# A change to a kernel

A Trainium2 kernel in raw Bass. Each change is traced through the code before it is run; then its result is given, and at the end why.

## The inputs

From the reference program:

~~~python
D_MODEL = 1024
BATCH = 1
SEQ = 512
DEPTH = 2
DEC_BATCH = 1
DEC_SEQ = 64
PAST_LEN = 128
CHUNK = 64
N_PAR_LAYERS = (DEPTH + 1) // 2
N_GM_LAYERS = DEPTH // 2
POOL_WINDOWS = (2, 4, 8, 16)
POOL_GROUPS = 4
POOL_GROUP_DIM = D_MODEL // 8
POOL_WIDTH = POOL_GROUPS * POOL_GROUP_DIM
POOL_STATE = max(POOL_WINDOWS) - 1
N_HEADS = 8
HEAD_DIM = D_MODEL // 16
N_KV_HEADS = 4
Q_PER_KV = N_HEADS // N_KV_HEADS
ATT_WIDTH = N_HEADS * HEAD_DIM
N_IDX_HEADS = 8
IDX_DIM = 64
TOPK_MAX = 256
Q_BLOCK = 128
ROPE_THETA = 500000.0
MIX_WIDTH = POOL_WIDTH + ATT_WIDTH
GM_CHUNK = 128
GM_HALF = D_MODEL
GM_GROUPS = 8
GM_GROUP_DIM = GM_HALF // GM_GROUPS
N_EXPERT_GROUPS = 4
EXPERTS_PER_GROUP = 8
N_EXPERTS = N_EXPERT_GROUPS * EXPERTS_PER_GROUP
TOPK_IN_GROUP = 2
D_EXPERT = D_MODEL // 4
MOE_BLOCK = 128
RMS_EPS = 1e-6
LN_EPS = 1e-5
kernel_name = "hybrid_pool_dsa_gmlp_hmoe_stream_step"
~~~

The reference program's inputs, by name, type and shape:

~~~text
x_prompt: float32 [1, 512, 1024]
x_sample: float32 [1, 64, 1024]
cache_k: float32 [1, 1, 128, 4, 64]
cache_v: float32 [1, 1, 128, 4, 64]
cache_idx_k: float32 [1, 1, 128, 64]
state_pool: float32 [1, 1, 15, 512]
norm_mix: float32 [2, 1024]
norm_ffn: float32 [2, 1024]
norm_final: float32 [1024]
par_w_in: float32 [1, 1024, 2120]
par_pool_w: float32 [1, 4, 128, 128]
par_pool_scale: float32 [1, 512]
par_w_out: float32 [1, 1024, 1024]
gm_w_in: float32 [1, 1024, 2048]
gm_ln_g: float32 [1, 1024]
gm_ln_b: float32 [1, 1024]
gm_ws: float32 [1, 8, 128, 128]
gm_bs: float32 [1, 8, 128]
gm_w_out: float32 [1, 1024, 1024]
moe_router_group: float32 [2, 1024, 4]
moe_router_expert: float32 [2, 1024, 32]
moe_w_gate: float32 [2, 32, 1024, 256]
moe_w_up: float32 [2, 32, 1024, 256]
moe_w_down: float32 [2, 32, 256, 1024]
~~~

## The kernel

This version passes the check below. Parts that the changes do not touch are left out, as marked.

~~~python
from contextlib import ExitStack
import numpy as np
import concourse.bass as bass
from concourse import mybir
F32 = mybir.dt.float32
F32R = mybir.dt.float32r
BF16 = mybir.dt.bfloat16
I32 = mybir.dt.int32
U32 = mybir.dt.uint32
ALU = mybir.AluOpType
ACT = mybir.ActivationFunctionType
AX = mybir.AxisListType
P = 128
D = 1024
C = D // P
TP, TS = 512, 64
T = TP + TS
PAST = 128
# ... lines 19 to 30 left out
FE = 256
BLK = 64
PAIRS = NE * BLK // P
# ... lines 34 to 36 left out
STEPS = PAIRS + 1
KEPT = 22
AFTER = KEPT // 2 + 1
COLUMN = list(range(AFTER)) + [PAIRS] + list(range(AFTER, PAIRS))
# ... lines 41 to 55 left out
for _name, _w in [("ident", P), ("cos", NT * 8), ("sin", NT * 8), ("tri", P), ("upper", P), ("ones", P),
                  ("iota", P), ("egrp", NE), ("base", NE), ("pick", NE), ("over", NE), ("iotak", NE), ("kept", NE), ("rcnt", NG * 16),
# ... lines 58 to 61 left out
def constants():
# ... lines 63 to 82 left out
    put("over", (NE + e % 2 - 1) * BLK - e * BLK + BIG)
# ... lines 84 to 92 left out
def build(nc, a, out):
    es = ExitStack()
    with es:
        sb = lambda name, shape, dt=F32: es.enter_context(nc.sbuf_tensor(name, shape, dt))
        sem = lambda name: es.enter_context(nc.semaphore(name))
        ps = [es.enter_context(nc.psum_tensor(f"bank{i}", [P, 512], F32)) for i in range(8)]
# ... lines 99 to 151 left out
        wgu = [ring[:, 12288 * b:12288 * b + 8192].rearrange("p (e w c n) -> p e w c n", e=2, w=2, c=C) for b in range(2)]
        wgu.append(dw[:, :, :, :].rearrange("p e c n -> p (e c n)").rearrange("p (e w c n) -> p e w c n", e=2, w=2, c=C))
# ... lines 154 to 179 left out
        xT = mid[:, 2048:4096].rearrange("p (b c n) -> p b c n", b=2, c=C)
# ... lines 181 to 190 left out
        high = [rounded(f"dw_high{i}", [P, C, 512], ring_at + 4 * lo) for i, lo in enumerate((4608, 8704))] * 3
# ... lines 192 to 252 left out
        s_dup, s_rope, s_tt, s_te = sem("keys_doubled"), sem("roped"), sem("heads_turned"), sem("heads_copied")
        s_is, s_ie, s_ia, s_mb = sem("index_scores"), sem("index_relu"), sem("index_added"), sem("mask_made")
        s_m0, s_pz = sem("mask0_made"), sem("line_zeroed")
        s_s, s_sm, s_ex = sem("scores"), sem("scores_masked"), sem("exp_done")
        s_pr, s_ptp, s_pte = sem("probs"), sem("probs_turned"), sem("probsT_copied")
        s_pv, s_oe = sem("pv_done"), sem("heads_out")
        s_pc, s_dt = sem("pool_chain"), sem("pool_diff")
        s_ops = sem("dense_out_done")
        s_lz, s_lg, s_m, s_cnt, s_slot = sem("logits_zeroed"), sem("logits"), sem("choices"), sem("counts"), sem("slots")
        s_dc, s_bf = sem("vector_chain"), sem("bf16_consts")
        s_ovf, s_nrm4 = sem("overflow_table"), sem("gate_exp_in")
        s_ge, s_gat = sem("gate_exp"), sem("gates")
        s_tab, s_tabc = sem("slots_inverted"), sem("slot_tab_written")
        s_kvo, s_poo, s_gvo = sem("kv_out"), sem("pool_state_out"), sem("gm_v_out")
        s_wst, s_wsm, s_gps, s_gev = sem("ws_turned"), sem("ws_masked"), sem("gm_in_done"), sem("gelu_done")
        s_ln, s_mx, s_mxe, s_gu, s_gth, s_gtl = (sem("v_normed"), sem("mixed"), sem("mixed_copied"), sem("gated"),
                                                sem("gated_high"), sem("gated_low"))
        s_gbt = sem("mix_bias_loaded")
# ... lines 271 to 283 stand in the diff
        s_xt, s_xte, s_gud = sem("x_turned"), sem("xT_copied"), sem("gate_up_done")
        s_sg, s_hh, s_ht2 = sem("silu_done"), sem("hidden"), sem("hidden_turned")
        s_hte, s_dd, s_yea, s_yed = sem("hiddenT"), sem("down_done"), sem("y_by_act"), sem("y_by_dve")
        s_moe = [sem(f"moe_done{l}") for l in L2]
        s_cl = [sem(f"y_loaded{j}") for j in range(NT)]
        o_cry, o_fr = ([sem(f"{n}{l}") for l in L2] for n in ("ov_carried", "ov_rows_out"))
        s_ord, s_tabk = sem("expert_order"), sem("slot_tab_reordered")
        o_wgu, o_wd, o_xg, o_t, o_te, o_gu = ([sem(f"ov_{n}{l}") for l in L2] for n in
                                              ("gate_up_loaded", "down_loaded", "gathered", "turned", "xT", "gate_up"))
        o_sg, o_h, o_ht, o_hte, o_d, o_y, o_sc = ([sem(f"ov_{n}{l}") for l in L2] for n in
                                                  ("silu", "hidden", "hid_turned", "hiddenT", "down", "y", "scattered"))
        IDX_TILES = [1, 2, 3, 4]
        idx = lambda b, lo, hi: [("index", (b - 1) * NIH + h) for h in range(lo, hi)]
        tasks = [("proj", 0, 0), ("proj", 0, 1), ("turn", 0)] + [("proj", 0, j) for j in range(2, NT)]
        tasks += [("proj", 1, 0), ("proj", 1, 1), ("turn", 1), ("proj", 1, 2), ("turn", 2)] + idx(1, 0, 4)
        tasks += [("proj", 1, 3), ("turn", 3)] + idx(1, 4, 8) + [("proj", 1, 4), ("turn", 4), ("pool", 0), ("turn", 5)]
        tasks += [("pool", 1)] + idx(2, 0, 2) + [("pool", 2)] + idx(2, 2, 4) + [("pool", 3)] + idx(2, 4, 6)
        tasks += [("pool", 4)] + idx(2, 6, 8) + [("pool", 5)] + idx(3, 0, 2) + [("pool", 6)] + idx(3, 2, 4)
# ... lines 302 to 304 left out
        UNIT = {t: n for n, t in enumerate(t for t in tasks if t[0] not in ("turn", "index"))}
# ... lines 306 to 319 left out
        def _(sp):
            def dense(q):
# ... lines 322 to 325 left out
                elif q < 5:
                    lo = PW_ + order(q)
                    src = a["par_w_in"][0, :, lo:lo + QC].rearrange("(p c) n -> p c n", c=C)
                elif q < 7:
                    src = a["par_w_out"][0, :, (q - 5) * 512:(q - 4) * 512].rearrange("(c p) n -> p c n", c=C)
                elif q < 11:
                    lo = [1024, 1536, 0, 512][q - 7]
                    src = a["gm_w_in"][0, :, lo:lo + 512].rearrange("(p c) n -> p c n", c=C)
                else:
                    src = a["gm_w_out"][0, :, (q - 11) * 512:(q - 10) * 512].rearrange("(c p) n -> p c n", c=C)
                sp.dma_start(dw[:, q % 2, :, 0:src.shape[2]], src).then_inc(s_dw[q % 2], 16)
            def load_gain(n):
                src = [a["norm_mix"][0], a["norm_ffn"][0], a["norm_mix"][1], a["norm_ffn"][1], a["norm_final"]][n]
                if n:
                    sp.wait_ge(s_h, NT * n)
                sp.dma_start(gain[:, :], src.partition_broadcast(P)).then_inc(s_gain, 16)
            def load_router(l):
                if l:
# ... lines 344 to 354 stand in the diff
                                 .rearrange("e (p c) n -> p (e c) n", c=2)).then_inc(signal, 16)
            def store_rows(n, l, tiles=range(NT)):
                for j in tiles:
                    sp.wait_ge(s_h, NT * n + j + 1)
                    sp.dma_start(h_rows[l][T0[j]:T0[j] + ROWS[j], :], row(n, j)[0:ROWS[j], :]).then_inc(s_hst[j % 2], 16)
# ... lines 360 to 368 stand in the diff
                fill(3, 0, 1)
                for i in range(4, 8):
                    fill(i, i % 3, i - 2)
                with sp.Fori(4, AFTER // 2) as r:
                    fill(2 * r, 0, 2 * r - 1)
                    fill(2 * r + 1, 1, 2 * r)
                fill(AFTER, 0, AFTER - 1)
                for i in range(AFTER + 1, PAIRS):
                    fill(i, i % 2, i)
                if l == 0:
                    for q in (7, 8):
                        dense(q)
                sp.wait_ge(s_ovf, l + 1)
                npairs = sp.value_load(ovf[0:1, NOV + 1:NOV + 2], min_val=0, max_val=NOV // 2)
                with sp.If(npairs > 0):
# ... lines 384 to 394 stand in the diff
                with sp.Else():
# ... lines 396 to 402 stand in the diff
                    sp.dma_start(cb[0:ROWS[j], j], y_rows[l][2 * T0[j]:2 * (T0[j] + ROWS[j]), :]
                                 .rearrange("(p k) n -> p k n", k=2)).then_inc(s_cl[j], 16)
            sp.dma_start(x[:, 0, :], a["x_prompt"][0, 0:P, :]).then_inc(s_xl[0], 16)
            load_gain(0)
            sp.dma_start(con[:, :], a["con"]).then_inc(s_con, 16)
            sp.dma_start(x[:, 1, :], a["x_prompt"][0, P:2 * P, :]).then_inc(s_xl[1], 16)
            dense(0)
            for j in range(2, 4):
                sp.dma_start(x[:, j, :], a["x_prompt"][0, P * j:P * j + P, :]).then_inc(s_xl[j], 16)
            sp.dma_start(x[0:TS, 4, :], a["x_sample"][0]).then_inc(s_xl[4], 16)
            sp.dma_start(kic, a["cache_idx_k"][0, 0]).then_inc(s_cache, 16)
            sp.dma_start(ckr, a["cache_k"][0, 0].rearrange("s h d -> s (h d)")).then_inc(s_cache, 16)
            sp.dma_start(vc, a["cache_v"][0, 0].rearrange("s h d -> s (h d)")).then_inc(s_cache, 16)
            sp.dma_start(sp15[:, :], a["state_pool"][0, 0]).then_inc(s_cache, 16)
            dense(1)
            sp.dma_start(pscale[:, :], a["par_pool_scale"][0].rearrange("(g p) -> p g", p=P), allow_slow_non_contiguous=True).then_inc(s_small, 16)
            load_router(0)
            sp.wait_ge(s_ssq, NT)
            sp.dma_start(pw[:, :, :], a["par_pool_w"][0].rearrange("g c d -> c g d")).then_inc(s_pwl, 16)
            load_gain(1)
            for q in range(2, 5):
                dense(q)
            sp.wait_ge(s_pev, UNIT["state", 1] + 1)
            for k in range(2):
# ... lines 427 to 433 stand in the diff
            for o, lo, w in ((2, OK_, 256), (3, OV, 256), (4, OKI, 64)):
                dst = out[o][0, 0] if o == 4 else out[o][0, 0].rearrange("t h d -> t (h d)")
                sp.dma_start(dst.rearrange("(j p) n -> p j n", p=P), R[:, 0:4, lo:lo + w]).then_inc(s_kvo, 16)
                dst = out[o + 4][0, 0] if o == 4 else out[o + 4][0, 0].rearrange("t h d -> t (h d)")
                sp.dma_start(dst, R[0:TS, 4, lo:lo + w]).then_inc(s_kvo, 16)
            store_rows(1, 0, range(0, 3))
            sp.wait_ge(s_pv, NU)
            downs(0, (2, 3), wdn[1], s_wd[1])
            store_rows(1, 0, range(3, 4))
# ... lines 443 to 452 stand in the diff
            experts(0)
            combine(0)
            for b in range(2):
                sp.dma_start(*((lng, a["gm_ln_g"][0].partition_broadcast(P)) if b else
                               (lnb, a["gm_ln_b"][0].partition_broadcast(P)))).then_inc(s_gml, 16)
            sp.dma_start(wsr, a["gm_ws"][0].rearrange("g t s -> t g s")).then_inc(s_gml, 16)
            load_router(1)
            load_gain(3)
            dense(9)
            sp.wait_ge(s_wst, 1)
            sp.dma_start(gbT, a["gm_bs"][0].partition_broadcast(P)).then_inc(s_gbt, 16)
            dense(10)
            sp.wait_ge(s_ln, NT)
# ... lines 466 to 483 stand in the diff
            experts(1)
            combine(1)
            for j in range(NT):
                sp.wait_ge(s_h, 4 * NT + j + 1)
                dst = out[0][0, T0[j]:T0[j] + P, :] if j < 4 else out[1][0]
                sp.dma_start(dst, row(4, j)[0:ROWS[j], :]).then_inc(s_hst[j % 2], 16)
            sp.wait_ge(s_hst[0], 16 * 9)
            sp.wait_ge(s_hst[1], 16 * 6)
            sp.wait_ge(s_gvo, 16)
            sp.wait_ge(s_poo, 16 * 2)
        @block.gpsimd
        def _(pool):
            done = [0]
            def link(ins):
                done[0] += 1
                ins.then_inc(s_pc, 1)
                pool.wait_ge(s_pc, done[0])
# ... lines 501 to 510 left out
            for g in range(NG):
                src, w = line[:, g, :], 1
                for i in range(g + 1):
                    dst = (ta, tb)[i % 2]
                    w *= 2
                    link(pool.tensor_tensor(dst[:, w - 1:LINE], src[:, w - 1:LINE], src[:, w - 1 - w // 2:LINE - w // 2], ALU.add))
                    src = dst
                dst = (ta, tb)[(g + 1) % 2]
                pool.tensor_tensor(dst[:, XP0:XP0 + 16], src[:, XP0:XP0 + 16], c_("rcnt", NG)[:, g, :], ALU.mult)
                link(pool.tensor_scalar(dst[:, XP0 + 16:LINE], src[:, XP0 + 16:LINE], 1.0 / w, None, ALU.mult))
                pool.tensor_tensor(dT[:, g, 0:TP], dst[:, XP0:XP0 + TP], line[:, g, XP0:XP0 + TP], ALU.subtract)
                link(pool.tensor_tensor(dT[:, g, TP:T], dst[:, XS0:LINE], line[:, g, XS0:LINE], ALU.subtract))
                pool.nop().then_inc(s_dt, 1)
            def carry(signal, to, before):
                pool.wait_ge(signal, before)
                pool.tensor_tensor(cell[:, to:to + 1], cell[:, 4:5], cell[:, 5:6], ALU.add).then_inc(signal, 1)
            def gather(l, n, b, signal):
                pool.indirect_dma_start(xg[:, b, :], None, h_rows[l], bass.IndirectOffsetOnAxis(ap=tab[:, n, 0:1], axis=0),
                                        bounds_check=T - 1, oob_is_err=False).then_inc(signal, 16)
            def scatter(l, i, b):
                pool.wait_ge(s_yea, i + 1 + STEPS * l)
                pool.wait_ge(s_yed, i + 1 + STEPS * l)
                pool.indirect_dma_start(y_rows[l], bass.IndirectOffsetOnAxis(ap=tab[:, COLUMN[i], 1:2], axis=0), yb[:, b, :], None,
                                        bounds_check=2 * T - 1, oob_is_err=False).then_inc(s_sc[b], 16)
            def weights_low(q):
                for k in range(2):
                    pool.wait_ge(s_hi, 2 * (q - 7) + k + 1)
                    part = dw[:, q % 2, 4 * k:4 * k + 4, :]
                    pool.tensor_tensor(dwl[:, q % 2, 4 * k:4 * k + 4, :], part, high[q - 7][:, 4 * k:4 * k + 4, :].bitcast(F32),
                                       ALU.subtract).then_inc(s_lo, 1)
            def hT_low(j, written, before):
                pool.wait_ge(written, before + j + 1)
                cols = slice(T0[j], T0[j] + ROWS[j])
                pool.tensor_tensor(hTl[:, :, cols], hTf[:, :, cols], hTh[:, :, cols].bitcast(F32), ALU.subtract).then_inc(s_hl, 1)
            for l in range(2):
                pool.wait_ge(s_tabc, l + 1)
                for b in range(2):
                    pool.wait_ge(s_hst[b], 16 * ((3 - b) * (l + 1)))
                pool.wait_ge(s_tp, (2 * NT - 1) * (l + 1))
# ... lines 550 to 556 stand in the diff
                    if i + 2 <= STEPS:
                        pool.wait_ge(s_xt, i + 1 + STEPS * l)
                        if i + 2 < STEPS:
                            gather(l, COLUMN[i + 2], b, s_xg[b])
                        else:
                            gather(l, STEPS, b, o_xg[l])
                    scatter(l, i, b)
                pool.wait_ge(s_ovf, l + 1)
                npairs = pool.value_load(ovf[0:1, NOV + 1:NOV + 2], min_val=0, max_val=NOV // 2)
                with pool.If(npairs > 0):
                    pool.tensor_tensor(cell[:, 2 * l + 1:2 * l + 2], cell[:, 4:5], cell[:, 5:6], ALU.add).then_inc(o_cry[l], 1)
                    pool.wait_ge(s_sc[1], 16 * FILLED[1] * (l + 1))
                    pool.nop().then_inc(o_fr[l], 1)
                    with pool.Fori(0, npairs) as m:
                        pool.wait_ge(o_t[l], m + 1)
                        carry(o_cry[l], 2 * l + 1, 7 * m + 1)
                        pool.tensor_copy(gix[:, :], tab[:, bass.ds(m + STEPS + 1, 1), :].rearrange("p a v -> p (a v)")).then_inc(o_cry[l], 1)
                        carry(o_cry[l], 2 * l + 1, 7 * m + 3)
                        pool.indirect_dma_start(xg[:, 1, :], None, h_rows[l], bass.IndirectOffsetOnAxis(ap=gix[:, 0:1], axis=0),
# ... lines 576 to 578 left out
                        pool.tensor_copy(six[:, :], tab[:, bass.ds(m + STEPS, 1), :].rearrange("p a v -> p (a v)")).then_inc(o_cry[l], 1)
                        carry(o_cry[l], 2 * l + 1, 7 * m + 6)
                        pool.indirect_dma_start(y_rows[l], bass.IndirectOffsetOnAxis(ap=six[:, 1:2], axis=0), yb[:, 1, :], None,
# ... lines 582 to 585 left out
                        pool.nop().then_inc(o_fr[l], 1)
                with pool.Else():
                    pass
                for b in range(2):
                    pool.wait_ge(s_sc[b], 16 * FILLED[b] * (l + 1))
                pool.wait_ge(o_xg[l], 16)
                pool.nop().then_inc(s_moe[l], 1)
# ... lines 593 to 599 left out
        def _(act):
            def copy(dst, src, scale=1.0):
                return act.activation(dst, src, ACT.Copy, scale=scale)
            def split(q):
# ... lines 604 to 606 left out
                elif q > 8:
# ... lines 608 to 610 left out
            def turned(j, dsts, low=None, at=None):
                low = 2 * (j % 2) if low is None else low
                at = T0[j] if at is None else at
                for dst in dsts:
                    for k in range(2):
                        ins = copy(dst[:, 4 * k:4 * k + 4, at:at + ROWS[j]],
# ... lines 617 to 627 left out
            def hT_copy(n, j, low=None):
# ... lines 629 to 631 left out
                elif n == 2:
# ... lines 633 to 642 left out
            def norm(n):
# ... lines 644 to 647 left out
                for j in range(NT):
# ... lines 649 to 652 left out
                    elif j + 1 < NT:
# ... lines 654 to 659 left out
                    elif n < 4:
# ... lines 661 to 674 left out
            def heads_turned(j):
# ... lines 676 to 679 left out
                dst = kT[:, :, T0[j]:T0[j] + P] if j < 4 else kTs[:, :, PAST:PAST + TS]
                copy(dst, b1[:, :, 0:ROWS[j]]).then_inc(s_te, 1)
            for task in tasks:
                if task[0] == "proj":
                    proj_copy(task[1], task[2])
                elif task[0] == "pool":
# ... lines 686 to 694 left out
                elif task[0] == "state":
# ... lines 696 to 699 left out
                elif task[0] == "map":
# ... lines 701 to 711 left out
                elif task[0] == "turn":
# ... lines 713 to 723 left out
                    else:
                        j = i - 1
                        copy(qiT[:, :, T0[j]:T0[j] + ROWS[j]], b0[:, :, 0:ROWS[j]])
                        dst = kiT[:, T0[j]:T0[j] + P] if j < 4 else kiTs[:, PAST:PAST + TS]
                        copy(dst, b1[:, 0, 0:ROWS[j]]).then_inc(s_te, 1)
# ... lines 729 to 742 left out
            def probsT(u):
# ... lines 744 to 749 left out
                src, dst = (z.rearrange("p (c n) -> p c n", c=4) for z in (ps[u % 2][:, :], pT[:, u % 2, :]))
                if b < 4:
                    copy(dst[:, 0:b + 1, :], src[:, 0:b + 1, :]).then_inc(s_pte, 1)
                else:
                    copy(dst[:, 0, 0:TS], src[:, 0, 0:TS])
                    copy(dst[0:TS, 1, 0:TS], src[0:TS, 1, 0:TS]).then_inc(s_pte, 1)
# ... lines 756 to 761 left out
            for g in range(NP2):
# ... lines 763 to 772 left out
                if g >= 8:
# ... lines 774 to 776 left out
                    elif g % 4 == 2:
# ... lines 778 to 785 left out
            def experts(l):
# ... lines 787 to 789 left out
                def turned(i, b, first=False, halves=2):
                    act.wait_ge(s_xt, i + 1 + STEPS * l)
                    if not first:
                        act.wait_ge(s_gud, i - 1 + STEPS * l)
                    for k in range(halves):
                        ins = copy(xT[:, b, 4 * k:4 * k + 4, :], ps[k][:, :].rearrange("p (c t) -> p c t", c=4))
                    ins.then_inc(s_xte, 1)
                def rest(i, b, g, first=False, last=False):
                    act.wait_ge(s_gud, i + 1 + STEPS * l)
                    if not (first and b == 0):
                        act.wait_ge(s_hh, i + STEPS * l)
                    act.activation(sg, ps[2 + b][:, 0:FE], ACT.Silu).then_inc(s_sg, 1)
                    if not last:
                        turned(i + 1, 1 - b, first and b == 0)
                    act.wait_ge(s_dd, i + 1 + STEPS * l)
                    if not first:
                        act.wait_ge(s_sc[b], 16 * g + 16 * FILLED[b] * l)
# ... lines 807 to 811 left out
                with act.Fori(1, STEPS // 2) as r:
                    rest(2 * r, 0, r)
                    rest(2 * r + 1, 1, r)
                rest(STEPS - 1, 0, STEPS // 2, last=True)
                act.wait_ge(s_ovf, l + 1)
                npairs = act.value_load(ovf[0:1, NOV + 1:NOV + 2], min_val=0, max_val=NOV // 2)
                with act.If(npairs > 0):
                    with act.Fori(0, npairs) as m:
                        act.wait_ge(o_t[l], m + 1)
                        for k in range(2):
                            ins = copy(xT[:, 1, 4 * k:4 * k + 4, :], ps[k][:, :].rearrange("p (c t) -> p c t", c=4))
                        ins.then_inc(o_te[l], 1)
                        act.wait_ge(o_gu[l], m + 1)
                        act.activation(sg, ps[3][:, 0:FE], ACT.Silu).then_inc(o_sg[l], 1)
# ... lines 826 to 869 left out
        def _(dve):
# ... lines 871 to 875 left out
            def inverse_root(r, square, root, e, dst):
                link(dve.reciprocal(dst, root))
                link(dve.scalar_tensor_tensor(st[0:r, 60:61], square, e, dst, ALU.add, ALU.mult))
                link(dve.tensor_scalar(st[0:r, 60:61], st[0:r, 60:61], dst, 3.0, ALU.mult, ALU.subtract))
                link(dve.scalar_tensor_tensor(dst, st[0:r, 60:61], -0.5, dst, ALU.mult, ALU.mult))
            def norm_tile(n, j):
# ... lines 882 to 884 left out
                if n in (1, 3) and j == NT - 1:
                    dve.nop().then_inc(s_root4, 1)
# ... lines 887 to 893 left out
            def last_by_gain(n, hf):
                cols = slice(hf * 512, hf * 512 + 512)
# ... lines 896 to 900 left out
            def norm(n, first):
                first(0)
                dve.wait_ge(s_gain, 16 * (n + 1))
                for j in range(NT):
                    if j + 1 < NT:
                        first(j + 1)
# ... lines 907 to 1009 left out
            def choose(lo, hi):
                n, t = hi - lo, slice(lo, hi)
# ... lines 1012 to 1041 left out
            for g in range(NP2):
# ... lines 1043 to 1049 left out
                elif g == 4:
# ... lines 1051 to 1053 left out
                elif g % 4 == 2:
                    tile_add(2 * (g // 4 - 1))
                elif g >= 8 and g % 4 == 0:
                    tile_add(2 * (g // 4 - 2) + 1)
                elif g >= 8 and g % 4 == 1:
# ... lines 1059 to 1084 left out
            def route(l):
# ... lines 1086 to 1090 left out
                dve.nop().then_inc(s_nrm4, 1)
# ... lines 1092 to 1100 left out
                dve.scalar_tensor_tensor(by_half(lim), ret, -BIG, by_half(c_("over")), ALU.mult, ALU.add)
# ... lines 1102 to 1164 left out
                dve.wait_ge(s_xt, 1 + STEPS * l)
                dve.tensor_copy(xT[:, 0, 4:8, :], ps[1][:, :].rearrange("p (c t) -> p c t", c=4)).then_inc(s_xt1, 1)
            def experts(l):
                def pair(i, b, g, first=False):
                    dve.wait_ge(s_sg, i + 1 + STEPS * l)
                    if not (first and b == 0):
                        dve.wait_ge(s_ht2, i + STEPS * l)
                    dve.tensor_tensor(hh, sg, ps[2 + b][:, FE:2 * FE], ALU.mult).then_inc(s_hh, 1)
                    dve.wait_ge(s_ht2, i + 1 + STEPS * l)
                    if not first:
                        dve.wait_ge(s_dd, i - 1 + STEPS * l)
                    dve.tensor_copy(hhT[:, b], ps[4][:, 0:256].rearrange("p (c n) -> p c n", c=2)).then_inc(s_hte, 1)
                    dve.wait_ge(s_dd, i + 1 + STEPS * l)
                    if not first:
                        dve.wait_ge(s_sc[b], 16 * g + 16 * FILLED[b] * l)
                    dve.tensor_copy(yb[:, b, 0:512], ps[6][:, :]).then_inc(s_yed, 1)
                pair(0, 0, 0, True)
                pair(1, 1, 0, True)
                with dve.Fori(1, STEPS // 2) as r:
                    pair(2 * r, 0, r)
                    pair(2 * r + 1, 1, r)
                pair(STEPS - 1, 0, STEPS // 2)
                dve.wait_ge(s_ovf, l + 1)
                npairs = dve.value_load(ovf[0:1, NOV + 1:NOV + 2], min_val=0, max_val=NOV // 2)
                with dve.If(npairs > 0):
                    with dve.Fori(0, npairs) as m:
                        dve.wait_ge(o_sg[l], m + 1)
                        dve.tensor_tensor(hh, sg, ps[3][:, FE:2 * FE], ALU.mult).then_inc(o_h[l], 1)
# ... lines 1193 to 1266 left out
        def _(pe):
            def turn(dst, src, k):
                return pe.transpose(dst, src, ident[0:k, 0:k])
# ... lines 1270 to 1283 left out
            def split_product(acc, q, j, hi, lo, ready=None, between=None):
                cols = slice(T0[j], T0[j] + ROWS[j])
                for c in range(C):
# ... lines 1287 to 1290 left out
                    for n, (left, right) in enumerate(((hi, high[q - 7]), (hi, dwl[:, q % 2]), (lo, high[q - 7]))):
# ... lines 1292 to 1294 left out
            def late_low_product(acc, q, j, hi, lo, between):
                cols = slice(T0[j], T0[j] + ROWS[j])
                pe.wait_ge(s_hth, j + 1)
                for c in range(C):
                    if c == C // 2:
                        between()
                    for n, right in enumerate((high[q - 7], dwl[:, q % 2])):
# ... lines 1302 to 1306 left out
            def plain_steps(bank, q, j, w, left, signal, n):
                r = ROWS[j]
                for c in range(C):
# ... lines 1310 to 1313 left out
                    if c == C - 1:
                        ins.then_inc(signal, 1)
                        if j == NT - 1:
                            pe.wait_ge(signal, n + 1)
                            pe.nop().then_inc(s_dwf, 1)
                    yield
            def proj_steps(q, j):
# ... lines 1321 to 1327 left out
                elif n >= 4:
# ... lines 1329 to 1341 left out
            for task in tasks:
# ... lines 1343 to 1349 left out
                elif task[0] == "pool":
# ... lines 1351 to 1359 left out
                    if m == 7:
                        pe.wait_ge(s_pps, n + 1)
                        pe.nop().then_inc(s_dwf, 1)
                elif task[0] == "state":
# ... lines 1364 to 1369 left out
                elif task[0] == "map":
# ... lines 1371 to 1380 left out
                elif task[0] == "turn":
# ... lines 1382 to 1391 left out
                    elif i < 6:
# ... lines 1393 to 1458 left out
            def probs_turn(g):
# ... lines 1460 to 1466 left out
                for u in (2 * g, 2 * g + 1):
                    pe.wait_ge(s_pr, u + 1)
                    for c, (k, _) in enumerate(chunks(b)):
                        ins = turn(ps[u % 2][0:k, c * P:c * P + r], sm[0:r, u % 4, c * P:c * P + k], r)
                    ins.then_inc(s_ptp, 1)
            def values(g):
# ... lines 1473 to 1480 left out
                for c, (k, vals) in enumerate(ch):
# ... lines 1482 to 1507 left out
            for g in range(NP2):
# ... lines 1509 to 1519 left out
                elif g >= 8 and g % 4 == 3:
# ... lines 1521 to 1531 left out
            def dense_out(k):
                for n in range(2 * NT):
# ... lines 1534 to 1541 left out
                    def other_tiles(c):
                        if c == 3:
                            logits(k, 2)
                        elif c == 5:
                            norm_turn(2 * k + 1, 3)
                        elif c == 7:
# ... lines 1548 to 1550 left out
                    if j == NT - 1:
                        pe.wait_ge(s_ops, 10 * k + n + 1)
                        pe.nop().then_inc(s_dwf, 1)
# ... lines 1554 to 1561 left out
                for j in range(NT):
                    for i in range(j + 1):
                        k, r = ROWS[i], ROWS[j]
                        w = cbf[0:k, 0, 0:r] if i == j else cbf[0:k, 1, 0:r]
                        pe.matmul(ps[5][0:r, NE * j:NE * j + NE], w, mbf[0:k, i, :], start=(i == 0), stop=(i == j))
                for i in range(NT):
                    ins = pe.matmul(ps[5][:, 160:192], cbf[0:ROWS[i], 1, :], mbf[0:ROWS[i], i, :],
                                    start=(i == 0), stop=(i == NT - 1))
                ins.then_inc(s_cnt, 1)
                pe.wait_ge(s_slot, l + 1)
                for i in range(2 * NT):
                    for h in range(2):
                        r = ROWS[i // 2]
                        ins = pe.matmul(ps[5][:, 192:192 + NPB], ohl[0:r, i, :], sval[0:r, h, i],
                                        start=(i == 0 and h == 0), stop=(i == 2 * NT - 1 and h == 1))
                ins.then_inc(s_tab, 1)
            def experts(l):
                def turn_rows(b):
# ... lines 1580 to 1595 stand in the diff
                    for c in range(2):
                        ins = turn(ps[4][:, c * P:(c + 1) * P], hh[:, c:FE:2], P)
                    return ins
                def down(b, w):
                    for c in range(2):
                        for hf in range(2):
                            for k in range(2):
                                ins = pe.matmul(ps[6 + hf][64 * k:64 * k + 64, :], hhT[:, b, c, 64 * k:64 * k + 64],
                                                w[:, k, c, hf * 512:hf * 512 + 512], start=(c == 0), stop=(c == 1))
                    return ins
                def turned(i, b, g, first=False):
                    pe.wait_ge(s_xg[b], 16 * g + 16 * FILLED[b] * l)
# ... lines 1608 to 1623 stand in the diff
                    if not (first and b == 0):
                        pe.wait_ge(s_hte, i + STEPS * l)
                    turn_hidden().then_inc(s_ht2, 1)
                    pe.wait_ge(s_wd[w], 32 * gw + 32 * FILLS[w] * l)
                    pe.wait_ge(s_hte, i + 1 + STEPS * l)
                    if not (first and b == 0):
                        pe.wait_ge(s_yea, i + STEPS * l)
# ... lines 1631 to 1646 stand in the diff
                        pe.nop().then_inc(o_d[l], 1)
                    pair(i, i % 2, i // 2 + 1, (i - 1) % 2, (i - 1) // 2, last=i == STEPS - 1)
                pe.wait_ge(s_ovf, l + 1)
                npairs = pe.value_load(ovf[0:1, NOV + 1:NOV + 2], min_val=0, max_val=NOV // 2)
                with pe.If(npairs > 0):
                    with pe.Fori(0, npairs) as m:
# ... lines 1653 to 1660 stand in the diff
                        pe.wait_ge(o_wd[l], 32 * m + 32)
                        down(1, wdn[0]).then_inc(o_d[l], 1)
                with pe.Else():
                    pass
            route(0)
            experts(0)
            norm_turn(2, 0)
            norm_turn(2, 1)
            def ws_turn():
                pe.wait_ge(s_gml, 48)
                pe.wait_ge(s_ht, TURNS[3])
                for g in range(8):
                    ins = turn(ps[g // 4][:, (g % 4) * P:(g % 4 + 1) * P], wsr[:, g, :], P)
                ins.then_inc(s_wst, 1)
            def gm_in(n):
                q, j = 7 + n // NT, n % NT
                r = ROWS[j]
# ... lines 1678 to 1686 left out
                if j == NT - 1:
                    pe.wait_ge(s_gps, n + 1)
                    pe.nop().then_inc(s_dwf, 1)
            def u_in(n):
                q, cols = 9 + n // 4, slice(n % 4 * P, (n % 4 + 1) * P)
# ... lines 1692 to 1694 left out
                for c in range(C):
                    for i, (w, rows) in enumerate(((high[q - 7], hTh), (dwl[:, q % 2], hTh), (high[q - 7], hTl))):
# ... lines 1697 to 1700 left out
                if n % 4 == 3:
                    pe.wait_ge(s_gps, 2 * NT + n + 1)
                    pe.nop().then_inc(s_dwf, 1)
# ... lines 1704 to 1725 left out
_INS = ["x_prompt", "x_sample", "cache_k", "cache_v", "cache_idx_k", "state_pool", "norm_mix", "norm_ffn", "norm_final",
        "par_w_in", "par_pool_w", "par_pool_scale", "par_w_out", "gm_w_in", "gm_ln_g", "gm_ln_b", "gm_ws", "gm_bs",
        "gm_w_out", "moe_router_group", "moe_router_expert", "moe_w_gate", "moe_w_up", "moe_w_down"]
_OUTS = [(1, TP, D), (1, TS, D), (1, 1, TP, NKV, HD), (1, 1, TP, NKV, HD), (1, 1, TP, HD), (1, 1, HIST, PW_),
         (1, 1, TS, NKV, HD), (1, 1, TS, NKV, HD), (1, 1, TS, HD), (1, 1, HIST, PW_), (1, 1, TS, D)]
def kernel(**inputs):
# ... lines 1732 to 1740 left out
    outs = [nc.dram_tensor(f"out_{i}", shape, F32, kind="ExternalOutput").ap() for i, shape in enumerate(_OUTS)]
# ... lines 1742 to 1744 left out
~~~

## The check

Each version is built for the chip and then run in the instruction-level simulator with its race detector on. The run must end, and the outputs must be finite and agree with the reference within bounds. A version can fail by a data race, a semaphore race, a deadlock, NaN or inf, wrong values, a read of memory that it has not written, or a refusal by the build. The simulator fills memory that was never written with NaN and refuses most reads of bytes that still belong to an earlier tile.

## Change 1, to the kernel above

~~~diff
--- before.py
+++ after.py
@@ -271,13 +271,11 @@
         s_lg3, s_lgc, s_root4, s_xt1 = (sem("logits_of_three_tiles"), sem("three_tiles_logits_copied"), sem("last_root"),
                                         sem("first_xT_second_half"))
         L2 = range(2)
-        s_wgu = [sem(f"gate_up_loaded{b}") for b in range(3)]
+        s_wgu = [sem(f"up_loaded{b}") for b in range(3)]
         s_wd = [sem(f"down_loaded{b}") for b in range(3)]
         FILLS = (7, 7, 2)
-        s_gis = sem("first_gathers_issued")
-        s_wga, s_guh = [sem(f"gate_up_first_half_loaded{b}") for b in range(3)], sem("gate_up_first_half_done")
-        HALVED = (6, 6, 1)
-        o_wga = [sem(f"ov_gate_up_first_half_loaded{l}") for l in L2]
+        s_wga, s_guh = [sem(f"gate_loaded{b}") for b in range(3)], sem("gate_done")
+        o_wga = [sem(f"ov_gate_loaded{l}") for l in L2]
         s_xg = [sem(f"gathered{b}") for b in range(2)]
         s_sc = [sem(f"scattered{b}") for b in range(2)]
         FILLED = (STEPS - STEPS // 2, STEPS // 2)
@@ -344,11 +342,12 @@
                     sp.wait_ge(s_lg, 1)
                 sp.dma_start(wr[:, :, 0:4], a["moe_router_group"][l].rearrange("(c p) n -> p c n", c=C)).then_inc(s_wr, 16)
                 sp.dma_start(wr[:, :, 4:36], a["moe_router_expert"][l].rearrange("(c p) n -> p c n", c=C)).then_inc(s_wr, 16)
-            def gate_ups(l, es_, dst, signal, ks=(0, 1), cs=slice(0, C)):
+            def weights(w, l, e, dst, signal):
+                sp.dma_start(dst, a[w][l, bass.ds(e, 1)].rearrange("e (p c) n -> p (e c) n", c=C)).then_inc(signal, 16)
+            def gate_ups(l, es_, b, ks=(0, 1)):
                 for k in ks:
-                    for i, w in enumerate(("moe_w_gate", "moe_w_up")):
-                        sp.dma_start(dst[:, k, i, cs], a[w][l, bass.ds(es_[k], 1)]
-                                     .rearrange("e (p c) n -> p (e c) n", c=C)[:, cs]).then_inc(signal, 16)
+                    weights("moe_w_gate", l, es_[k], wgu[b][:, k, 0], s_wga[b])
+                    weights("moe_w_up", l, es_[k], wgu[b][:, k, 1], s_wgu[b])
             def downs(l, es_, dst, signal):
                 for k in range(2):
                     sp.dma_start(dst[:, k], a["moe_w_down"][l, bass.ds(es_[k], 1)]
@@ -360,9 +359,12 @@
             def experts(l):
                 def fill(i, b, used):
                     es_ = [sp.value_load(order_[0:1, bass.ds(2 * i + k, 1)], min_val=0, max_val=NE - 1) for k in range(2)]
-                    for k, (free, signal) in enumerate(((s_guh, s_wga[b]), (s_gud, s_wgu[b]))):
-                        sp.wait_ge(free, used + STEPS * l)
-                        gate_ups(l, es_, wgu[b], signal, (0, 1), slice(4 * k, 4 * k + 4))
+                    sp.wait_ge(s_guh, used + STEPS * l)
+                    for k in range(2):
+                        weights("moe_w_gate", l, es_[k], wgu[b][:, k, 0], s_wga[b])
+                    sp.wait_ge(s_gud, used + STEPS * l)
+                    for k in range(2):
+                        weights("moe_w_up", l, es_[k], wgu[b][:, k, 1], s_wgu[b])
                     sp.wait_ge(s_dd, used + STEPS * l)
                     downs(l, es_, wdn[b], s_wd[b])
                 sp.wait_ge(s_ord, l + 1)
@@ -384,11 +386,10 @@
                     with sp.Fori(0, npairs) as m:
                         sp.wait_ge(o_d[l], m + 1)
                         es_ = [sp.value_load(ovf[0:1, bass.ds(2 * m + k, 1)], min_val=0, max_val=NE - 1) for k in range(2)]
-                        for signal, cs in ((o_wga[l], slice(0, 4)), (o_wgu[l], slice(4, 8))):
-                            for k, e in enumerate(es_):
-                                for i, w in enumerate(("moe_w_gate", "moe_w_up")):
-                                    sp.dma_start(wgu[0][:, k, i, cs], a[w][l, bass.ds(e, 1)]
-                                                 .rearrange("e (p c) n -> p (e c) n", c=C)[:, cs]).then_inc(signal, 16)
+                        for k, e in enumerate(es_):
+                            weights("moe_w_gate", l, e, wgu[0][:, k, 0], o_wga[l])
+                        for k, e in enumerate(es_):
+                            weights("moe_w_up", l, e, wgu[0][:, k, 1], o_wgu[l])
                         for k, e in enumerate(es_):
                             sp.dma_start(wdn[0][:, k], a["moe_w_down"][l, bass.ds(e, 1)]
                                          .rearrange("e (p c) n -> p (e c) n", c=2)).then_inc(o_wd[l], 16)
@@ -396,7 +397,7 @@
                     pass
             def third_pair(l, k):
                 sp.wait_ge(s_dwf, 6 * (l + 1) + 1 - k)
-                gate_ups(l, (4, 5), wgu[2], s_wgu[2], (k,))
+                gate_ups(l, (4, 5), 2, (k,))
             def combine(l):
                 sp.wait_ge(s_moe[l], 1)
                 for j in range(NT):
@@ -427,7 +428,7 @@
                 sp.dma_start(out[5 + 4 * k][0, 0], pool_out[k][0:HIST, :]).then_inc(s_poo, 16)
             dense(5)
             sp.wait_ge(s_ia, 4 * NIH)
-            gate_ups(0, (0, 1), wgu[0], s_wgu[0])
+            gate_ups(0, (0, 1), 0)
             dense(6)
             downs(0, (4, 5), wdn[2], s_wd[2])
             sp.wait_ge(s_rope, 2 * NT)
@@ -443,10 +444,11 @@
             sp.wait_ge(s_ops, 2 * NT)
             sp.wait_ge(s_kvo, 16 * 6)
             downs(0, (0, 1), wdn[0], s_wd[0])
-            gate_ups(0, (2, 3), wgu[1], s_wgu[1], (0,))
+            gate_ups(0, (2, 3), 1, (0,))
             store_rows(1, 0, range(4, NT))
-            gate_ups(0, (2, 3), wgu[1], s_wgu[1], (1,))
-            sp.wait_ge(s_gis, 1)
+            gate_ups(0, (2, 3), 1, (1,))
+            for b in range(2):
+                sp.wait_ge(s_xg[b], 16)
             third_pair(0, 1)
             third_pair(0, 0)
             load_gain(2)
@@ -466,18 +468,19 @@
             sp.dma_start(out[10][0, 0], v[0:TS, 4, :]).then_inc(s_gvo, 16)
             dense(11)
             dense(12)
-            gate_ups(1, (0, 1), wgu[0], s_wgu[0], (0,))
+            gate_ups(1, (0, 1), 0, (0,))
             downs(1, (4, 5), wdn[2], s_wd[2])
             third_pair(1, 1)
-            gate_ups(1, (0, 1), wgu[0], s_wgu[0], (1,))
+            gate_ups(1, (0, 1), 0, (1,))
             store_rows(3, 1, range(0, 3))
             sp.wait_ge(s_dwf, 13)
             downs(1, (0, 1), wdn[0], s_wd[0])
             store_rows(3, 1, range(3, 4))
-            gate_ups(1, (2, 3), wgu[1], s_wgu[1], (0,))
+            gate_ups(1, (2, 3), 1, (0,))
             store_rows(3, 1, range(4, NT))
-            gate_ups(1, (2, 3), wgu[1], s_wgu[1], (1,))
-            sp.wait_ge(s_gis, 2)
+            gate_ups(1, (2, 3), 1, (1,))
+            for b in range(2):
+                sp.wait_ge(s_xg[b], 16 * FILLED[b] + 16)
             third_pair(1, 0)
             downs(1, (2, 3), wdn[1], s_wd[1])
             load_gain(4)
@@ -550,7 +553,6 @@
                 pool.wait_ge(s_rt4, 2 * (l + 1))
                 for b in range(2):
                     gather(l, b, b, s_xg[b])
-                pool.nop().then_inc(s_gis, 1)
                 pool.wait_ge(s_tabk, l + 1)
                 for i in range(STEPS):
                     b = i % 2
@@ -1580,16 +1582,17 @@
                     for c in range(C):
                         ins = turn(ps[c // 4][:, (c % 4) * P:(c % 4 + 1) * P], xg[:, b, c:D:C], P)
                     return ins
-                def up(b, w, first=False, second=None, over=False):
-                    for c in range(C):
-                        if first and c == C // 2:
-                            pe.wait_ge(s_xt1, l + 1)
-                        if second and c == C // 2:
-                            pe.wait_ge(*second)
-                        for k in range(2):
-                            ins = pe.matmul(ps[2 + b][64 * k:64 * k + 64, :].rearrange("p (w n) -> p w n", w=2),
-                                            xT[:, b, c, 64 * k:64 * k + 64], w[:, k, :, c, :], start=(c == 0), stop=(c == C - 1))
-                        if c == C // 2 - 1 and not over:
+                def up(b, w, first=False, up_landed=None, over=False):
+                    for i in range(2):
+                        if up_landed and i:
+                            pe.wait_ge(*up_landed)
+                        for c in range(C):
+                            if first and i == 0 and c == C // 2:
+                                pe.wait_ge(s_xt1, l + 1)
+                            for k in range(2):
+                                ins = pe.matmul(ps[2 + b][64 * k:64 * k + 64, FE * i:FE * i + FE],
+                                                xT[:, b, c, 64 * k:64 * k + 64], w[:, k, i, c, :], start=(c == 0), stop=(c == C - 1))
+                        if i == 0 and not over:
                             ins.then_inc(s_guh, 1)
                     return ins
                 def turn_hidden():
@@ -1608,16 +1611,13 @@
                     if not first:
                         pe.wait_ge(s_xte, i + STEPS * l)
                     turn_rows(b).then_inc(s_xt, 1)
-                def pair(i, b, g, w, gw, first=False, last=False, whole=False, again=False):
-                    landed = (s_wgu[w], 64 * gw + 64 * FILLS[w] * l)
-                    if whole:
-                        pe.wait_ge(*landed)
-                    elif not again:
-                        pe.wait_ge(s_wga[w], 64 * gw + 64 * (HALVED[w] * l - 1))
+                def pair(i, b, g, w, gw, first=False, last=False):
+                    landed = 32 * gw + 32 * FILLS[w] * l
+                    pe.wait_ge(s_wga[w], landed)
                     pe.wait_ge(s_xte, i + 1 + STEPS * l)
                     if not first:
                         pe.wait_ge(s_hh, i - 1 + STEPS * l)
-                    up(b, wgu[w], first and b == 0, None if whole or again else landed).then_inc(s_gud, 1)
+                    up(b, wgu[w], first and b == 0, (s_wgu[w], landed)).then_inc(s_gud, 1)
                     if not last:
                         turned(i + 1, 1 - b, g + b)
                     pe.wait_ge(s_hh, i + 1 + STEPS * l)
@@ -1631,16 +1631,16 @@
                         pe.wait_ge(s_yed, i + STEPS * l)
                     down(b, wdn[w]).then_inc(s_dd, 1)
                 turned(0, 0, 1, True)
-                pair(0, 0, 1, 0, 1, first=True, whole=True)
-                pair(1, 1, 1, 1, 1, first=True, whole=True)
-                pair(2, 0, 2, 2, 1, whole=True)
+                pair(0, 0, 1, 0, 1, first=True)
+                pair(1, 1, 1, 1, 1, first=True)
+                pair(2, 0, 2, 2, 1)
                 pair(3, 1, 2, 0, 2)
                 pair(4, 0, 3, 1, 2)
                 pair(5, 1, 3, 2, 2)
                 with pe.Fori(3, AFTER // 2) as r:
                     pair(2 * r, 0, r + 1, 0, r)
                     pair(2 * r + 1, 1, r + 1, 1, r)
-                pair(AFTER, 0, AFTER // 2 + 1, 1, AFTER // 2 - 1, again=True)
+                pair(AFTER, 0, AFTER // 2 + 1, 1, AFTER // 2 - 1)
                 for i in range(AFTER + 1, STEPS):
                     if i == STEPS - 1:
                         pe.wait_ge(s_dd, STEPS - 1 + STEPS * l)
@@ -1653,8 +1653,8 @@
                         pe.wait_ge(o_xg[l], 16 * m + 16)
                         turn_rows(1).then_inc(o_t[l], 1)
                         pe.wait_ge(o_te[l], m + 1)
-                        pe.wait_ge(o_wga[l], 64 * m + 64)
-                        up(1, wgu[0], second=(o_wgu[l], 64 * m + 64), over=True).then_inc(o_gu[l], 1)
+                        pe.wait_ge(o_wga[l], 32 * m + 32)
+                        up(1, wgu[0], up_landed=(o_wgu[l], 32 * m + 32), over=True).then_inc(o_gu[l], 1)
                         pe.wait_ge(o_h[l], m + 1)
                         turn_hidden().then_inc(o_ht[l], 1)
                         pe.wait_ge(o_hte[l], m + 1)
~~~

### Trace

1. The diff, hunk by hunk.
 - Semaphores: `s_wgu` is renamed, `s_gis` and `HALVED` go, and `s_wga`, `s_guh`, `o_wga` get new names.
 - `weights` is new. `gate_ups` now takes a slot number and sends gate to `s_wga[b]` and up to `s_wgu[b]`.
 - `fill`: the split of `wgu[b]` goes from contraction half (c 0..3, 4..7) to matrix (gate, up).
 - SP's overflow loads get the same split on `o_wga`/`o_wgu`.
 - Callers of `gate_ups` are adapted. The two `s_gis` waits become waits on `s_xg[0]` and `s_xg[1]`.
 - Pool loses `nop().then_inc(s_gis, 1)`.
 - PE `up`: the loop becomes matrix, then c, then k, writing half banks of `ps[2 + b]`. `pair` has new thresholds and loses `whole`/`again`; the overflow thresholds drop to 32.

2. Names. `s_gis`, `HALVED`, `whole`, `again` and `second` have no remaining use in the printed lines. `"gate_loaded{b}"`, `"up_loaded{b}"`, `"gate_done"` and `"ov_gate_loaded{l}"` match no other printed name; "gate_up_done" and "ov_gate_up_loaded" differ. The semaphore count falls by one.

3. Shapes. `wgu[b]` is viewed `p e w c n` with e=2, w=2, c=8, n=256. `wgu[b][:, k, 0]` is [128, 8, 256]. The source `a[w][l, ds(e, 1)]`, rearranged `e (p c) n -> p (e c) n`, is also [128, 8, 256]. The moving operand `w[:, k, i, c, :]` is [128, 256] and the output `ps[2 + b][64k:64k+64, FE*i:FE*i+FE]` is [64, 256]. Lhs columns are 64 and output rows 64. For i=1 the output covers columns 256..511 of the same bank, so each matmul stays inside one bank. These operands are legal.

4. Does the second `start` in the same bank ruin the gate sums? The gate group runs c=0..7 for both k, then the up group opens with `start=(c == 0)`. The Trainium skill's PSUM page says a first matmul clears the written bits of the whole bank on the quadrants it writes, but leaves the data. The gate columns are complete when the up group opens and receive no further matmul, so they keep their sums. The two k halves occupy partitions 0..63 and 64..127, hence different quadrants, so interleaving them is safe. The up columns start with cleared bits and accumulate over c. Columns 0..255 hold gate for `Silu` over `0:FE`, and columns 256..511 hold up for the DVE multiply over `FE:2 * FE`, the same layout as before.

5. The first `xT`. Pair 0 has `first and b == 0`. PE waits on `s_xt1` at i=0, c=4, before reading the DVE-written half of `xT[:, 0]`. The i=1 pass comes later in the same stream, so it is covered too. Pair 1 passes False but waits for `s_xte` at 2; the other pairs also wait on their full count.

6. Weight counts. PAIRS is 16 with NE=32, STEPS is 17, KEPT 22 gives AFTER 12. Slot 0 receives pairs 0, 3, 6, 8, 10, 12, 14: seven. Slot 1 receives 1, 4, 7, 9, 11, 13, 15: seven. Slot 2 receives 2 and 5. `FILLS = (7, 7, 2)` agrees. Each fill adds 2 x 16 = 32 to `s_wga` and 32 to `s_wgu`, including the up-front `gate_ups` and the two `third_pair` calls. Threshold `32 * gw + 32 * FILLS[w] * l`: pair 0 waits 32; pair 5 on slot 2 waits 64; pair 10 (r=5, slot 0) waits 160, its fifth fill. Pair 16 (w=1, gw=8-1=7) waits 224. In layer 1, pair 0 waits 256 and pair 2 on slot 2 waits 96. All equal the exact running totals.

7. The former `again` pair. Step 12 reuses slot 1 with gw = 5, so it waits for 160, which pair 11 already met. Could fill 13 overwrite slot 1 meanwhile? `fill(13, 1, 13)` waits `s_guh` 13 for gate, and that is step 12's own gate end; its up load waits `s_gud` 13. The weights stay until read.

8. Can a gate refill overwrite weights still being read? `s_guh` is incremented on the last gate matmul, i=0, c=7, k=1. The TensorE page states that matmuls complete in program order, so all 16 gate matmuls are done. Later matmuls of that pair read only `w` index 1. First trip: `fill(3, 0, 1)` waits gate 1 and up 1 of pair 0. Middle: `fill(8, 0, 7)` waits count 7, that is pair 6, slot 0's last user. Last: `fill(15, 1, 15)` waits count 15, step 14 on slot 1. Layer 1 adds 17, and each layer emits 17 increments of each. No gap appears.

9. Could two fills in flight share a semaphore and satisfy a wait early? A gate refill follows `s_guh` of the slot's previous user, which waited on the previous `s_wga` total. An up refill follows `s_gud`, after the `s_wgu` wait. At the front, k=0 and k=1 share a semaphore, but PE waits for the total of 32. Each wait therefore requires every DMA counted in it.

10. Overflow path. Each m loads two gates to `o_wga` and two ups to `o_wgu`; PE waits `32 * m + 32` on each, the second before i=1. Loads wait `o_d[l]` m+1, so slot 0 is released by pair 15 (via `s_dd` at 16) or by the preceding overflow trip. `over=True` suppresses `s_guh`, keeping layer 1's base at 17. This path adds up.

11. The new SP waits. Layer 0 waits 16 on each `s_xg[b]`, met by the first two gathers. Layer 1 waits 16*9+16 = 160 and 16*8+16 = 144. Slot 0 has 1 gather plus i=0,2,..,14, nine; slot 1 has 1 plus i=1,3,..,13, seven, eight in total, since i=15 goes to `o_xg`. Thus the thresholds mark the first gather of each slot in layer 1. Could a later gather fill the count early? Its issue waits `s_xt`, which PE increments only after waiting for the former full `s_xg` value. No mixing occurs.

12. Is there a cycle through that wait? The old `s_gis` nop already stood behind all waits before the gathers, so SP already depended on them at this point. What is added is only completion of those gathers, which needs their rows, already required through `s_hst`. Pool's next instruction after the removed nop is the `s_tabk` wait, and nothing else read `s_gis`. SP then proceeds to `third_pair`, which supplies pair 2; pairs 0 and 1 of layer 0 have their gate and up loads issued beforehand. In layer 1, slot 1's downs follow the wait, but neither first gather needs them. No cycle closes.

13. Weighing. Hidden lines such as the body of `dense` cannot be judged, but the destinations and order of the loads do not move there. The riskiest new access is the refill of the gate half while the up matmuls still run; it is closed by `if i == 0 and not over: ins.then_inc(s_guh, 1)` with matrix-separated regions. The bank-wide clear is closed by the gate group being finished first. No fault remains, so the forecast is a pass.

Verdict before the run: it passes the check (chance of passing: 90 in 100).

### Result

The version passed the check. It also gave the right result on a Trainium2 chip.

## Why change 1 passed

A near version deadlocked:

~~~text
DeadlockException: Deadlock detected!
simulate(): machine quiescent with 5 timeline(s) still parked — deadlock:
  Core 0: PE waits for SP, SP waits for PE.
  The program has branches, so an instruction said to be still to come may never run.
  Core 0: PE is stuck at I-5961 (EventSemaphore, just before kernel.py:1592): gate_up_first_half_loaded0 (Sem194) is 32 and must be >= 64. SP I-266 (DMACopy, kernel.py:347) would add 16, but comes 1 instruction after I-8839, where SP is stuck; 17 more instructions would add to it.
[cut]
~~~

From that version to this one (the hunks that bear on the fault; 6 others are left out):

~~~diff
--- before.py
+++ after.py
@@ -272,10 +272,9 @@
                                         sem("first_xT_second_half"))
         L2 = range(2)
-        s_wgu = [sem(f"gate_up_loaded{b}") for b in range(3)]
+        s_wgu = [sem(f"up_loaded{b}") for b in range(3)]
         s_wd = [sem(f"down_loaded{b}") for b in range(3)]
         FILLS = (7, 7, 2)
-        s_wga, s_guh = [sem(f"gate_up_first_half_loaded{b}") for b in range(3)], sem("gate_up_first_half_done")
-        HALVED = (6, 6, 1)
-        o_wga = [sem(f"ov_gate_up_first_half_loaded{l}") for l in L2]
+        s_wga, s_guh = [sem(f"gate_loaded{b}") for b in range(3)], sem("gate_done")
+        o_wga = [sem(f"ov_gate_loaded{l}") for l in L2]
         s_xg = [sem(f"gathered{b}") for b in range(2)]
         s_sc = [sem(f"scattered{b}") for b in range(2)]
@@ -344,11 +343,10 @@
                 sp.dma_start(wr[:, :, 0:4], a["moe_router_group"][l].rearrange("(c p) n -> p c n", c=C)).then_inc(s_wr, 16)
                 sp.dma_start(wr[:, :, 4:36], a["moe_router_expert"][l].rearrange("(c p) n -> p c n", c=C)).then_inc(s_wr, 16)
-            def weights(i, l, e, dst, signal):
-                sp.dma_start(dst[:, i], a[("moe_w_gate", "moe_w_up")[i]][l, bass.ds(e, 1)]
-                             .rearrange("e (p c) n -> p (e c) n", c=C)).then_inc(signal, 16)
-            def gate_ups(l, es_, dst, signal, ks=(0, 1)):
+            def weights(w, l, e, dst, signal):
+                sp.dma_start(dst, a[w][l, bass.ds(e, 1)].rearrange("e (p c) n -> p (e c) n", c=C)).then_inc(signal, 16)
+            def gate_ups(l, es_, b, ks=(0, 1)):
                 for k in ks:
-                    for i in range(2):
-                        weights(i, l, es_[k], dst[:, k], signal)
+                    weights("moe_w_gate", l, es_[k], wgu[b][:, k, 0], s_wga[b])
+                    weights("moe_w_up", l, es_[k], wgu[b][:, k, 1], s_wgu[b])
             def downs(l, es_, dst, signal):
                 for k in range(2):
@@ -362,8 +360,10 @@
                 def fill(i, b, used):
                     es_ = [sp.value_load(order_[0:1, bass.ds(2 * i + k, 1)], min_val=0, max_val=NE - 1) for k in range(2)]
-                    for i_, (free, signal) in enumerate(((s_guh, s_wga[b]), (s_gud, s_wgu[b]))):
-                        sp.wait_ge(free, used + STEPS * l)
-                        for k in range(2):
-                            weights(i_, l, es_[k], wgu[b][:, k], signal)
+                    sp.wait_ge(s_guh, used + STEPS * l)
+                    for k in range(2):
+                        weights("moe_w_gate", l, es_[k], wgu[b][:, k, 0], s_wga[b])
+                    sp.wait_ge(s_gud, used + STEPS * l)
+                    for k in range(2):
+                        weights("moe_w_up", l, es_[k], wgu[b][:, k, 1], s_wgu[b])
                     sp.wait_ge(s_dd, used + STEPS * l)
                     downs(l, es_, wdn[b], s_wd[b])
@@ -387,7 +387,8 @@
                         sp.wait_ge(o_d[l], m + 1)
                         es_ = [sp.value_load(ovf[0:1, bass.ds(2 * m + k, 1)], min_val=0, max_val=NE - 1) for k in range(2)]
-                        for i, signal in enumerate((o_wga[l], o_wgu[l])):
-                            for k, e in enumerate(es_):
-                                weights(i, l, e, wgu[0][:, k], signal)
+                        for k, e in enumerate(es_):
+                            weights("moe_w_gate", l, e, wgu[0][:, k, 0], o_wga[l])
+                        for k, e in enumerate(es_):
+                            weights("moe_w_up", l, e, wgu[0][:, k, 1], o_wgu[l])
                         for k, e in enumerate(es_):
                             sp.dma_start(wdn[0][:, k], a["moe_w_down"][l, bass.ds(e, 1)]
@@ -1611,14 +1612,11 @@
                         pe.wait_ge(s_xte, i + STEPS * l)
                     turn_rows(b).then_inc(s_xt, 1)
-                def pair(i, b, g, w, gw, first=False, last=False, whole=False, again=False):
-                    landed = (s_wgu[w], 64 * gw + 64 * FILLS[w] * l)
-                    if whole:
-                        pe.wait_ge(*landed)
-                    elif not again:
-                        pe.wait_ge(s_wga[w], 64 * gw + 64 * (HALVED[w] * l - 1))
+                def pair(i, b, g, w, gw, first=False, last=False):
+                    landed = 32 * gw + 32 * FILLS[w] * l
+                    pe.wait_ge(s_wga[w], landed)
                     pe.wait_ge(s_xte, i + 1 + STEPS * l)
                     if not first:
                         pe.wait_ge(s_hh, i - 1 + STEPS * l)
-                    up(b, wgu[w], first and b == 0, None if whole or again else landed).then_inc(s_gud, 1)
+                    up(b, wgu[w], first and b == 0, (s_wgu[w], landed)).then_inc(s_gud, 1)
                     if not last:
                         turned(i + 1, 1 - b, g + b)
@@ -1634,7 +1632,7 @@
                     down(b, wdn[w]).then_inc(s_dd, 1)
                 turned(0, 0, 1, True)
-                pair(0, 0, 1, 0, 1, first=True, whole=True)
-                pair(1, 1, 1, 1, 1, first=True, whole=True)
-                pair(2, 0, 2, 2, 1, whole=True)
+                pair(0, 0, 1, 0, 1, first=True)
+                pair(1, 1, 1, 1, 1, first=True)
+                pair(2, 0, 2, 2, 1)
                 pair(3, 1, 2, 0, 2)
                 pair(4, 0, 3, 1, 2)
@@ -1656,6 +1654,6 @@
                         turn_rows(1).then_inc(o_t[l], 1)
                         pe.wait_ge(o_te[l], m + 1)
-                        pe.wait_ge(o_wga[l], 64 * m + 64)
-                        up(1, wgu[0], second=(o_wgu[l], 64 * m + 64), over=True).then_inc(o_gu[l], 1)
+                        pe.wait_ge(o_wga[l], 32 * m + 32)
+                        up(1, wgu[0], up_landed=(o_wgu[l], 32 * m + 32), over=True).then_inc(o_gu[l], 1)
                         pe.wait_ge(o_h[l], m + 1)
                         turn_hidden().then_inc(o_ht[l], 1)
~~~

The fragile place is the pairing of semaphore thresholds with the DMAs that feed them. A fill by matrix issues two gate loads and two up loads, so `s_wga[b]` and `s_wgu[b]` each rise by 32 per fill. `landed = 32 * gw + 32 * FILLS[w] * l` asks for exactly that on both. `gate_ups` feeds both semaphores too, so the first fills follow the same rule and `whole` and `HALVED` can go.

The near version had already split fills by matrix, but kept `64 * gw + 64 * (HALVED[w] * l - 1)`. That suited the original half-contraction fill, where each half was four DMAs. Pair 3 (slot 0, gw 2) needed 128 - 64 = 64, while fill 3 had added 2 x 16 = 32: the message's "is 32 and must be >= 64". The next gate load for slot 0 is in `fill(6, 0, 4)`, behind a wait for `s_guh` at 4, which needs pair 3's gate pass. SP is likely stuck there, since the missing DMA comes one instruction after its stop. The rule comes from the code: a threshold must not exceed what the loads issued before it can add.

Not run: its `landed` of 128 for `s_wgu[0]` against 64 + 32 = 96, and, on any overflow trip, the wait of 64 against 32, would also have hung.

The trace in hindsight. Step 6 decided it: slots 0, 1 and 2 are filled 7, 7 and 2 times, each fill adds 32 per semaphore, and pair 3 needs 64 = 32 from the first load plus 32 from fill 3. Recounted, pair 10's 160, pair 16's 224 and layer 1's 256 and 96 hold, as do 160 and 144 in step 11. Step 7 rightly settles the reused slot at 160, and step 10 counts the overflow as 32 per trip. Steps 5 and 12 lean partly on left-out lines for the producers of `s_xte` and of the waits before Pool's first gathers; the pass settles both as to deadlock. The pass and the correct chip result also support step 4's reading of the bank clear.

To carry over. When a load is split differently across two semaphores, recount the DMAs per fill on each one and compare every wait's threshold with that total, including the first fills, the second layer and the overflow loop.
